# A change to a kernel

A Trainium2 kernel in raw Bass. Each change is traced through the code before it is run; then its result is given, and at the end why.

## The inputs

From the reference program:

~~~python
D_MODEL = 1024
BATCH = 1
SEQ = 256
DEPTH = 1
GRID_W = 64
CTX_LEN = 256
CHUNK = 64
GLA_HEADS = 4
GLA_DK = 64
GLA_DV = 128
GLA_GATE_RANK = 16
GLA_GATE_TAU = 16.0
RET_HEADS = 4
RET_DK = 128
RET_DV = 128
RET_GAMMA_EXP0 = 5
ROPE_BASE = 10000.0
N_EXPERTS = 16
EC_CAPACITY_FACTOR = 2
EXPERT_FF = 1408
N_ADA = 6
EPS = 1e-6
GLA_QK = GLA_HEADS * GLA_DK
GLA_V = GLA_HEADS * GLA_DV
RET_QK = RET_HEADS * RET_DK
RET_V = RET_HEADS * RET_DV
MIX_WIDTH = GLA_V + RET_V
IN_WIDTHS = (GLA_QK, GLA_QK, GLA_V, 2 * GLA_GATE_RANK, GLA_V, RET_QK, RET_QK, RET_V, RET_V)
IN_WIDTH = sum(IN_WIDTHS)
IN_SPLIT_POINTS = tuple(int(p) for p in np.cumsum(IN_WIDTHS)[:-1])
F32 = jnp.float32
DEPTH_2 = 2
D_MIX = D_MODEL
N_MIXERS = 4
GROUP_W = D_MIX // N_MIXERS
N_PARTS = 10
D_IN = N_PARTS * GROUP_W
CONV_A_K = 31
DIFF_HEADS = 4
DIFF_DQK = GROUP_W // (2 * DIFF_HEADS)
DIFF_DV = 2 * DIFF_DQK
ROPE_HALF = DIFF_DQK // 2
Q_BLOCK = 128
CHUNK_2 = 128
SG_GROUPS = 4
CONV_D_K = 3
def setup_inputs(seed=0):
    out = dict(first_inputs(seed))
    for name, value in second_inputs(seed + 1).items():
        if name != "x":
            out[name + "_2"] = value
    return out
def setup_inputs(seed=0):
    import zlib
    import numpy as np
    out = dict(_drawn_inputs(seed))
    spreads = {}
    factors = {'norm1_w': 4.676,
     'gla_gate_b': 5.121,
     'gla_norm_w': 8.0,
     'ret_norm_w': 7.799,
     'norm2_w': 5.976,
     'conv_a_b_2': 8.0,
     'ln_a_g_2': 7.263,
     'ln_a_b_2': 64.0,
     'lam_q1_2': 4.025,
     'lam_k1_2': 5.82,
     'lam_q2_2': 8.0,
     'lam_k2_2': 8.0,
     'subln_g_2': 7.027,
     'sg_ln_g_2': 7.622,
     'sg_ln_b_2': 64.0,
     'sg_b_2': 7.55,
     'norm2_g_2': 3.54}
    for name, (base, spread) in spreads.items():
        noise = np.random.default_rng([zlib.crc32(name.encode()), seed]).standard_normal(out[name].shape)
        drawn = base * np.exp(spread * noise) if base else spread * noise
        out[name] = jnp.asarray(drawn.astype(out[name].dtype))
    for name, factor in factors.items():
        out[name] = (out[name] * factor).astype(out[name].dtype)
    return out
~~~

## The kernel

This version passes the check below. Parts that the changes do not touch are left out, as marked.

~~~python
from contextlib import ExitStack
import numpy as np
import concourse.bass as bass
from concourse import mybir
F32 = mybir.dt.float32
F32R = mybir.dt.float32r
ACT = mybir.ActivationFunctionType
ALU = mybir.AluOpType
AX = mybir.AxisListType
P = 128
T = 256
N2 = 2 * T
D = 1024
KT = D // P
# ... lines 15 to 20 left out
E, CAP, FF = 16, 32, 1408
FT = FF // P
FQ = FF // 4
GW = 256
D_FF = 4096
DQ = 32
LAM_INIT = [0.8 - 0.6 * float(np.exp(-0.3 * l)) for l in range(2)]
EXP_CLAMP = 43.0
SLOT = 4096
NSLOT = 6
# ... lines 31 to 72 left out
    t2 = np.arange(2)[None, :] * P + p[:, None]
# ... lines 74 to 84 left out
    rot2 = np.zeros((P, P))
# ... lines 86 to 90 left out
    c2 = {"cos2": np.cos(ang2), "sin2": np.sin(ang2), "rot2": rot2, "ones64": (j // 64) == (i // 64)}
# ... lines 92 to 95 left out
def build(nc, ap, out):
    with ExitStack() as ctx:
        TOTAL = 52995
        big = ctx.enter_context(nc.sbuf_tensor("big", [P, TOTAL], F32))
        PB = [ctx.enter_context(nc.psum_tensor(f"bank{i}", [P, 512], F32))[:, :] for i in range(8)]
        BIG_AT = nc.sbuf_base - 4 * TOTAL
        sems = {}
        def S(name):
            if name not in sems:
                sems[name] = ctx.enter_context(nc.semaphore(name))
            return sems[name]
# ... lines 107 to 109 left out
        PERS = TOTAL - pers
        ARENA1 = 3 * SLOT
        ARENA2 = NSLOT * SLOT
        def view(off, *dims, parts=slice(0, P)):
            n = 1
            for d in dims:
                n *= d
            a = big[parts, off:off + n]
            if len(dims) == 2:
                a = a.rearrange("p (a b) -> p a b", a=dims[0])
            if len(dims) == 3:
                a = a.rearrange("p (a b c) -> p a b c", a=dims[0], b=dims[1])
            if len(dims) == 4:
                a = a.rearrange("p (a b c d) -> p a b c d", a=dims[0], b=dims[1], c=dims[2])
            return a
# ... lines 125 to 137 left out
        def c2(name, *dims):
            return view(PERS + names2["cR"][0] + C2_AT[name][0], *dims)
# ... lines 140 to 143 left out
        def v2(layer, name, *dims):
            return view(PERS + V2_BASE + layer * V2_N + V2_AT[name][0], *dims)
        assert C2_N + 2 * 4 * P + 2 * V2_N <= C1_N
        sgw = view(PERS + SW_AT, 2, 4, P)
        ident, ones, sel2 = c0("ident", P), c0("ones", P), c0("sel2", 2)
        def slot(s, *dims):
            return view(s * SLOT, *dims)
# ... lines 151 to 176 left out
        H_AT = PERS + names2["h"][0]
# ... lines 178 to 206 left out
        GLU_W, CX_W = T + 30, T + 2
# ... lines 208 to 213 left out
        qf, kf, vt, uf, sv = b4("qf", 2, N2), b4("kf", 2, N2), b4("vt", 4, GW), b4("uf", 2, N2), b4("sv", 4, GW)
        bgf, tg, tc = b4("bg", 2, N2), b4("tg", 2, N2), b4("tc", 2, N2)
        glu = b4("glu", 2, 2, GLU_W)
        cx = b4("cx", 2, 2, CX_W)
        Eb = b4("E", 2, 2, 512)
        acca, accd = view(B4["E"][0], 2, N2), view(B4["E"][0] + 1024, 2, N2)
        WT = b4("WT", 2, 512)
        s4 = b4("s4", 64)
        mix = h
        def parts32r(name, off, *dims):
            n = int(np.prod(dims))
# ... lines 225 to 252 stand in the diff
            def link(ins):
                n[0] += 1
                ins.then_inc(S(name), 1)
                eng.wait_ge(S(name), n[0])
            return link
        def bc(a, axis, shape):
            return a.unsqueeze(axis).to_broadcast(shape)
        w_in1 = ap["w_in"][0].rearrange("(k p) n -> p k n", p=P)
        def cols(w, a, n):
            return w.rearrange("(k p) n -> p k n", p=P)[:, :, a:a + n]
# ... lines 263 to 285 left out
        class Tiles:
            def __init__(self):
                self.owner = []
            def add(self, owner):
                self.owner.append(owner)
                return len(self.owner) - 1
            def emptied(self, n):
                o = self.owner[n]
                return S("tile_out_" + o), sum(1 for x in self.owner[:n + 1] if x == o)
        NORMS = [(0, 0, N2), (1, 1, T), (None, 2, T), (2, 3, N2), (3, 5, N2), (4, 4, N2), (5, 6, T), (None, 7, T)]
        def affine_no(k):
# ... lines 297 to 316 stand in the diff
        for l_ in range(2):
            PROJ2_AT.append(at)
# ... lines 319 to 323 left out
        UNIT_AT = [0, 16]
        def n_a(groups):
            return sum(t[5] == "A" for g in groups for t in g)
# ... lines 327 to 330 left out
        A_TILES_BEFORE = [n_a(proj1_tiles()), n_a(proj1_tiles()) + n_a(proj2_tiles(0))]
# ... lines 332 to 336 left out
        def _(sp):
            used = [0] * NSLOT
            freed = [(S(f"slot_free{c}"), 5) if c < 3 else None for c in range(NSLOT)]
            def load(s, dst, src, freed_by):
                if freed[s] is not None:
                    sp.wait_ge(*freed[s])
                sp.dma_start(dst, src).then_inc(S(f"slot_full{s}"), 16)
                used[s] += 1
                freed[s] = freed_by
# ... lines 346 to 363 left out
                     (S("tile_in"), PROJ1_END[-1] + 4 * (n + 1)))
            sp.wait_ge(S("tile_in"), PROJ1_END[-1] + KT)
# ... lines 366 to 368 left out
            with sp.Fori(0, E) as i:
                for q in range(12):
                    s = q % 6
                    sp.wait_ge(S(f"slot_free{s}"), free0[s] + 2 * i + q // 6 + 1)
                    if q < 4:
                        dst, src = slot(s, 2, FF), wg[i][:, 2 * q:2 * q + 2, :]
                    elif q < 8:
                        dst, src = slot(s, 2, FF), wu[i][:, 2 * q - 8:2 * q - 6, :]
                    else:
                        a, b = DOWN_T[q - 8]
                        dst, src = slot(s, b - a, D), wd[i][:, a:b, :]
                    sp.dma_start(dst, src).then_inc(S(f"slot_full{s}"), 16)
# ... lines 381 to 416 stand in the diff
        @block.gpsimd
        def _(pool):
            pool.dma_start(resid[:, :, 0:T], ap["xT"]).then_inc(S("tokens_in"), 16)
            pool.dma_start(resid[:, :, T:N2], ap["ctxT"]).then_inc(S("tokens_in"), 16)
            pool.dma_start(big[:, PERS + names2["cR"][0]:PERS + names2["cR"][0] + C1_N], ap["c1"]).then_inc(S("c1_in"), 16)
            pool.dma_start(wgz, cols(ap["w_in"][0], 1024, 32)).then_inc(S("c1_in"), 16)
            pool.dma_start(gw[0:33, :], ap["gw"]).then_inc(S("c1_in"), 16)
            pool.dma_start(wr, ap["wr"]).then_inc(S("c1_in"), 16)
            pool.wait_ge(S("h_d"), 1)
            pool.wait_ge(S("sq_a"), 1)
            pool.dma_start(resid[:, :, T:N2], ap["ctx2T"]).then_inc(S("second_in"), 16)
# ... lines 428 to 434 left out
        def _(pe):
# ... lines 436 to 441 left out
            def mm(o, l, r, start=True, stop=True):
                return nc.tensor.matmul(o, l, r, start=start, stop=stop)
            def take(s):
                pe.wait_ge(S(f"slot_full{s}"), 16 * (used[s] + 1))
# ... lines 446 to 482 left out
            def bank_free(n):
                if n >= 4:
                    s, v = tiles.emptied(n - 4)
                    pe.wait_ge(s, v)
            def project(spec, weights, src, act_view=None):
                M, N, tok_major, col, tt, owner, _, _ = spec
                n = tiles.add(owner)
                bank_free(n)
                for k in range(KT):
                    if tok_major:
                        m = mm(PB[n % 4][0:M, 0:N], src[:, k, tt * P:(tt + 1) * P], weights[:, k, col:col + N],
                               k == 0, k == KT - 1)
                    else:
                        m = mm(PB[n % 4][0:M, 0:N], weights[:, k, col:col + P], src[:, k, 0:N],
                               k == 0, k == KT - 1)
                m.then_inc(S("tile_in"), 1)
                return m
# ... lines 500 to 512 left out
                    q = tiles.add("D")
# ... lines 514 to 516 left out
                    m.then_inc(S("tile_in"), 1)
# ... lines 518 to 523 left out
                pe.wait_ge(S("tile_out_" + x), tiles.owner.count(x))
# ... lines 525 to 750 left out
            for layer in range(2):
                nf = N2 if layer == 0 else T
                k0 = 3 + 2 * layer
# ... lines 754 to 776 stand in the diff
                        m = mm(PB[2 + g // 2][(g % 2) * 64:(g % 2) * 64 + 64, x * P:(x + 1) * P],
                               sv[:, x, g * 64:(g + 1) * 64], sgw[:, layer, g, :])
                m.then_inc(S("sg_ps"), 1)
                pe.wait_ge(S("qk2_ready"), layer + 1)
                pe.wait_ge(S("mixers_done"), layer + 1)
                units = attn_units(layer)
                u0 = UNIT_AT[layer]
                def scores(u):
                    s_, qt, hh = units[u]
                    if u >= 2:
                        pe.wait_ge(S("exp_done"), u0 + u - 1)
                    a, nk = (hh % 2) * 64, 512 if s_ == 0 else 256
                    for comp in range(2):
                        r = slice(a + 32 * comp, a + 32 * comp + 32)
# ... lines 791 to 809 stand in the diff
                                          (hh // 2) * T + qt * P:(hh // 2) * T + (qt + 1) * P],
# ... lines 811 to 846 stand in the diff
                        pe.wait_ge(S("h1_ready"), 32 * layer + 8 * i + 4 * c + 4)
# ... lines 848 to 861 stand in the diff
        U_AT = {(0, 0): (5, 0), (2, 0): (5, 256), (2, 1): (6, 0), (1, 0): (7, 0), (1, 1): (7, 256), (3, 1): (4, 0)}
        @block.scalar
        def _(act):
# ... lines 865 to 867 left out
            act.sem_inc(S("h1_relu"), 4)
# ... lines 869 to 894 left out
                ins_fn().then_inc(S("tile_out_A"), 1)
# ... lines 896 to 916 left out
                        act.wait_ge(S("tile_in"), n + 1)
# ... lines 918 to 921 left out
                        i_.then_inc(S("tile_out_A"), 1)
# ... lines 923 to 999 left out
            with act.Fori(0, E) as i:
# ... lines 1001 to 1007 left out
                A(bcs, PB[7], ACT.Copy).then_inc(S("bcs_out"), 1)
                act.wait_ge(S("slot_free5"), 2 * i + 2 + 1)
                act.wait_ge(S("z_ps"), i + 1)
                A(ye, PB[6][:, 0:256], ACT.Copy).then_inc(S("ye_out"), 1)
# ... lines 1012 to 1015 left out
            FUNC = {None: ACT.Copy, "silu": ACT.Silu, "gelu": ACT.Gelu_apprx_tanh, "sigmoid": ACT.Sigmoid}
# ... lines 1017 to 1029 stand in the diff
                act.wait_ge(S("ln_var"), layer + 1)
                A(rs[:, 0:nf], rs[:, 0:nf], ACT.Sqrt).then_inc(S("ln_std"), 1)
                act.wait_ge(S("sv_var"), layer + 1)
                A(s4[:, 12:12 + nf // P], s4[:, 12:12 + nf // P], ACT.Sqrt).then_inc(S("sv_std"), 1)
# ... lines 1034 to 1038 left out
                units = attn_units(layer)
                u0 = UNIT_AT[layer]
                def exps(u):
# ... lines 1042 to 1045 left out
                    for comp in range(2):
                        i_ = A(Eb[:, u % 2, comp, 0:nk], PB[2 * (u % 2) + comp][:, 0:nk], ACT.Exp,
                               bias=s4[:, 16 + 2 * (u % 2) + comp:17 + 2 * (u % 2) + comp], scale=float(DQ) ** -0.5,
# ... lines 1049 to 1051 left out
                for u, (s_, qt, hh) in enumerate(units):
                    if u + 1 < len(units):
                        exps(u + 1)
                    nk = 512 if s_ == 0 else 256
                    act.wait_ge(S("wt_ps"), u0 + u + 1)
# ... lines 1057 to 1085 stand in the diff
        def _(dve):
# ... lines 1087 to 1093 stand in the diff
            def norm_squares(k, n):
                tt(h[:, 4:8, 0:n], resid[:, 4:8, 0:n], resid[:, 4:8, 0:n], ALU.mult).then_inc(S("sq_d"), 1)
# ... lines 1096 to 1100 left out
            def norm_rest(k, n):
                dve.wait_ge(S("ss"), k + 1)
                V.tensor_scalar(rs[:, 0:n], PB[4][:, 0:n], 1.0 / D, EPS, ALU.mult, ALU.add).then_inc(S("ms"), 1)
                dve.wait_ge(S("rms"), k + 1)
                link(V.reciprocal(rs[:, 0:n], rs[:, 0:n]))
                a, w, _ = NORMS[k]
# ... lines 1107 to 1109 left out
                if n > T:
                    layer, _, row = NORM_SETS[a]
# ... lines 1112 to 1141 left out
                        dve.wait_ge(S("tile_in"), n + 1)
# ... lines 1143 to 1145 left out
                    dve.wait_ge(S("tile_in"), n + 1)
# ... lines 1147 to 1166 left out
            dve.wait_ge(S("tile_in"), PROJ1_END[-1])
# ... lines 1168 to 1272 left out
                dve.wait_ge(S("tile_in"), n + 1)
# ... lines 1274 to 1331 left out
            for layer in range(2):
                nf = N2 if layer == 0 else T
                ns = nf // T
# ... lines 1335 to 1341 stand in the diff
                link(tt(s4[:, 24:56].rearrange("p (a b) -> p a b", a=1), lam[:, 1:2, 0, :], lam[:, 1:2, 1, :], ALU.mult))
                V.reduce_sum(s4[:, 1:2], s4[:, 24:56], AX.X).then_inc(S("lam_in"), 1)
                n = PROJ2_AT[layer]
# ... lines 1345 to 1352 stand in the diff
                            if x:
                                dve.wait_ge(S("taps"), TAPS_AT[0] - 1)
                                i_ = V.scalar_tensor_tensor(seg(acc, m), win, sc, seg(acc, m), ALU.mult, ALU.add)
                            else:
                                b_ = bias[:, m:m + 1] if bias is not None else 0.0
                                i_ = V.tensor_scalar(seg(acc, m), win, sc, b_, ALU.mult, ALU.add) if bias is not None \
                                    else V.tensor_scalar(seg(acc, m), win, sc, None, ALU.mult)
                            i_.then_inc(S("taps"), 1)
# ... lines 1361 to 1367 stand in the diff
                            tt(dst, PB[n % 4][0:M, 0:N].rearrange("p (s t) -> p s t", s=ns),
                               func[1].rearrange("p (s t) -> p s t", s=ns), ALU.mult).then_inc(S("tile_out_D"), 1)
                            d_out[0] += 1
# ... lines 1371 to 1391 stand in the diff
                link(V.reduce_sum(s4[:, 8:8 + nt], svv, AX.X))
# ... lines 1393 to 1400 left out
                tt(acca[:, :, 0:nf], acca[:, :, 0:nf], bc(rs[:, 0:nf], 1, [P, 2, nf]), ALU.mult).then_inc(S("ln_out"), 1)
                dve.wait_ge(S("sv_std"), layer + 1)
                link(V.reciprocal(s4[:, 12:12 + nt], s4[:, 12:12 + nt]))
# ... lines 1404 to 1421 stand in the diff
                    m4 = mix[:, 4 + gt, 0:nf].rearrange("p (a b) -> p a b", b=P)
# ... lines 1423 to 1427 left out
                V.tensor_copy(s4[:, 57:58], s4[:, 4:5]).then_inc(S("mixers_done"), 1)
                units = attn_units(layer)
                u0 = UNIT_AT[layer]
# ... lines 1431 to 1441 left out
                for u, (s_, qt, hh) in enumerate(units):
# ... lines 1443 to 1446 left out
                    dve.wait_ge(S("exp_done"), u0 + u + 1)
                    link(V.reciprocal(s4[:, c_:c_ + 2], s4[:, c_:c_ + 2]))
                    link(tt(s4[:, c_ + 1:c_ + 2], s4[:, c_ + 1:c_ + 2], s4[:, 4:5], ALU.mult))
# ... lines 1450 to 1455 stand in the diff
                link(i_)
                tt(tg[:, :, 0:nf], mix[:, 2:4, 0:nf], mix[:, 2:4, 0:nf], ALU.mult).then_inc(S("osq_ready"), 1)
# ... lines 1458 to 1462 left out
                link(V.reciprocal(tc[:, :, 0:nf], tc[:, :, 0:nf]))
# ... lines 1464 to 1469 stand in the diff
                        c_ = slice(s_ * T, (s_ + 1) * T)
# ... lines 1471 to 1473 left out
                for dt in range(KT):
# ... lines 1475 to 1486 stand in the diff
                        dve.wait_ge(S("h1_relu"), 32 * layer + 8 * i + n + 1 + 4)
                        tt(h1[:, c, q, 0:nf], h1[:, c, q, 0:nf], h1[:, c, q, 0:nf], ALU.mult) \
                            .then_inc(S("h1_sq"), 1)
                        return
                    for dt in (2 * q, 2 * q + 1):
                        dve.wait_ge(S(f"y_ps{c}"), 32 * layer + 8 * i + dt + 1 + 9)
                        dve.wait_ge(S("y_out"), 64 * layer + 16 * i + 8 * c + dt + 1)
                        add_residual(dt, PB[4 + dt % 4], 40).then_inc(S("y_out"), 1)
                def h1_low(i, n):
                    c, q = n // 4, n % 4
# ... lines 1497 to 1516 stand in the diff
def pack_inputs(inputs):
    I = {k: np.asarray(v) for k, v in inputs.items()}
    def fm(a):
        return np.ascontiguousarray(a.T.reshape(-1, P, a.shape[0]).transpose(1, 0, 2))
# ... lines 1521 to 1524 left out
    c0, c1, c2 = shape_constants()
# ... lines 1526 to 1568 left out
~~~

## The check

Each version is built for the chip and then run in the instruction-level simulator with its race detector on. The run must end, and the outputs must be finite and agree with the reference within bounds. A version can fail by a data race, a semaphore race, a deadlock, NaN or inf, wrong values, a read of memory that it has not written, or a refusal by the build. The simulator fills memory that was never written with NaN and refuses most reads of bytes that still belong to an earlier tile.

## Change 1, to the kernel above

~~~diff
--- before.py
+++ after.py
@@ -225,28 +225,42 @@
             a = nc.alloc_sbuf_tensor_at(name, [P, n], F32R, offset=BIG_AT + 4 * off)[:, :]
             return a.rearrange("p (a b) -> p a b", a=dims[0]) if len(dims) == 2 else a
         NWB, WU = 4, KT * P
-        h_hi = [parts32r(f"h_hi{k}", 4 * SLOT + k * N2, N2) for k in range(KT)]
+        h_hi = [parts32r(f"h_hi{k}", 3 * SLOT + k * N2, N2) for k in range(KT)]
         h_lo = [parts32r(f"h_lo{k}", H_AT + k * N2, N2) for k in range(KT)]
-        w_hi = [parts32r(f"w_hi{n}", 5 * SLOT + n * WU, WU) for n in range(NWB)]
-        w_lo = [parts32r(f"w_lo{n}", ARENA2 + n * WU, WU) for n in range(NWB)]
-        h1 = view(ARENA2 + NWB * WU, 2, 4, N2)
-        h1_lo = [parts32r(f"h1_lo{c}", ARENA2 + NWB * WU + 4 * c * N2, 4, N2) for c in range(2)]
-        h1_hi = [parts32r(f"h1_hi{c}", ARENA2 + NWB * WU + (8 + 4 * c) * N2, 4, N2) for c in range(2)]
-        assert ARENA2 + NWB * WU + 16 * N2 <= PERS and H_AT % 8 == 0
+        w_hi = [parts32r(f"w_hi{n}", 4 * SLOT + n * WU, WU) for n in range(NWB)]
+        w_lo = [parts32r(f"w_lo{n}", 5 * SLOT + n * WU, WU) for n in range(NWB)]
+        assert NWB * WU == SLOT and ARENA2 == 6 * SLOT
+        MLP_SLOT = [0, 1, 2, 6]
+        h1 = view(ARENA2 + SLOT, 2, 4, N2)
+        h1_lo = [parts32r(f"h1_lo{c}", ARENA2 + SLOT + 4 * c * N2, 4, N2) for c in range(2)]
+        h1_hi = [parts32r(f"h1_hi{c}", ARENA2 + SLOT + (8 + 4 * c) * N2, 4, N2) for c in range(2)]
+        assert ARENA2 + SLOT + 16 * N2 <= PERS and H_AT % 8 == 0
+        UNITS = 20 + KT + 4 * 16
+        LEAD = 16
+        def proj_unit(layer, j):
+            if j < 20:
+                g = j // 4
+                col = proj2_tiles(layer)[g][j % 4][3]
+                return slot(g % 3, KT, 512)[:, :, col:col + P]
+            q = j - 20
+            return slot((5 + q // 4) % 3, KT, 512)[:, :, q % 4 * P:(q % 4 + 1) * P]
         def w_unit(n):
             c, q = n // 4 % 2, n % 4
             if n < 8:
-                return slot(c, KT, 512)[:, :, q * P:(q + 1) * P]
-            return slot(2 + c, 4, D)[:, :, q * 256:(q + 1) * 256]
-        def w_split(t, n):
-            return t[n % NWB].rearrange("p (k n) -> p k n", k=KT if n < 8 else 4)
+                return slot(MLP_SLOT[c], KT, 512)[:, :, q * P:(q + 1) * P]
+            return slot(MLP_SLOT[2 + c], 4, D)[:, :, q * 256:(q + 1) * 256]
+        def w_split(t, n, k=KT):
+            return t[n % NWB].rearrange("p (k n) -> p k n", k=k)
+        def round_split(t, n):
+            return w_split(t, n, KT if n < 8 else 4)
+        def split_no(layer, j):
+            return UNITS * layer + j
         def unit_done(layer, i, n):
-            if n < 0:
-                i, n = i - 1, n + 16
             c, q = n // 4 % 2, n % 4
             if n < 8:
                 return S(f"h1_ps{c}"), 16 * layer + 4 * i + q + 2
             return S(f"y_ps{c}"), 32 * layer + 8 * i + 2 * q + 2 + 9
+        MIX_ORDER = [0, 1, 4, 5, 6, 7, 2, 3]
         mlp_loads = []
         def linker(eng, name):
             n = [0]
@@ -297,20 +311,20 @@
             return sum(1 for a, _, _ in NORMS[:k] if a is not None)
         def wide_no(k):
             return sum(1 for _, _, n in NORMS[:k] if n == N2)
-        PARTS2 = [(8, 9), (0, 1), (2, 3), (4, 5), (6, 7)]
+        PARTS2 = [(0, 1), (8, 9), (2, 3), (4, 5), (6, 7)]
         def proj2_tiles(layer):
             nf = N2 if layer == 0 else T
             def fm(col, m, owner, dst, func, n=nf):
                 return (P, n, False, col + m * P, None, owner, dst, func)
-            out = [[fm(0, m, "A", tc[:, m, 0:nf], None) for m in range(2)]
+            out = [[fm(256, m, "A", tg[:, m, 0:nf], "sigmoid") for m in range(2)]
+                   + [fm(0, m, "D", glu[:, m, 0:nf // T, 15:15 + T], ("times", tg[:, m, 0:nf], m)) for m in range(2)],
+                   [fm(0, m, "A", tc[:, m, 0:nf], None) for m in range(2)]
                    + [fm(256, m, "D", cx[:, m, 0:nf // T, 1:1 + T], ("times", tc[:, m, 0:nf], m)) for m in range(2)],
-                   [fm(256, m, "A", tg[:, m, 0:nf], "sigmoid") for m in range(2)]
-                   + [fm(0, m, "D", glu[:, m, 0:nf // T, 15:15 + T], ("times", tg[:, m, 0:nf], m)) for m in range(2)],
                    [fm(0, m, "A", qf[:, m, 0:nf], None) for m in range(2)]
                    + [fm(256, m, "A", kf[:, m, :], None, N2) for m in range(2)],
-                   [(P, 256, True, 0, x, "A", vt[:, x, :], None) for x in range(4)]
+                   [(P, 512, True, m * P, None, "A", vt[:, :, m * P:(m + 1) * P], None) for m in range(2)]
                    + [fm(256, m, "A", uf[:, m, 0:nf], "gelu") for m in range(2)],
-                   [(P, 256, True, 0, x, "A", sv[:, x, :], "gelu") for x in range(nf // P)]
+                   [(P, nf, True, m * P, None, "A", sv[:, 0:nf // P, m * P:(m + 1) * P], "gelu") for m in range(2)]
                    + [fm(256, m, "A", bgf[:, m, 0:nf], None) for m in range(2)]]
             return out
         PROJ2_AT, OUT2_AT, at = [], [], PROJ1_END[-1] + KT
@@ -381,36 +395,35 @@
             for s in range(NSLOT):
                 used[s] += 2 * E
                 freed[s] = (S(f"slot_free{s}"), free0[s] + 2 * E + 1)
+            freed[3] = freed[4] = freed[5] = None
             for layer in range(2):
-                seq = 0
-                groups = proj2_tiles(layer)
-                n = PROJ2_AT[layer]
-                for (a, b), g in zip(PARTS2, groups):
-                    n += len(g)
-                    load(seq, slot(seq, KT, 512), cols(ap["w_in_2"][layer], a * GW, 512), (S("tile_in"), n))
-                    seq = (seq + 1) % NSLOT
-                for q in range(2):
-                    load(seq, slot(seq, KT, 512), cols(ap["w_out_2"][layer], 512 * q, 512),
-                         (S("tile_in"), OUT2_AT[layer] + 4 * (q + 1)))
-                    seq = (seq + 1) % NSLOT
+                for q in range(7):
+                    if q < 5:
+                        a, b = PARTS2[q]
+                        src = cols(ap["w_in_2"][layer], a * GW, 512)
+                    else:
+                        src = cols(ap["w_out_2"][layer], 512 * (q - 5), 512)
+                    load(q % 3, slot(q % 3, KT, 512), src,
+                         (S("w_lo_ready"), split_no(layer, 4 * (q + 1)) + LEAD))
                 mlp_loads.append(used[:4])
-                for s in range(4):
+                for s in range(3):
                     sp.wait_ge(*freed[s])
+                sp.wait_ge(S("mix2_ready"), layer + 1)
+                b = split_no(layer, 28)
                 w1 = ap["mlp_w1_2"][layer].rearrange("(k p) (j n) -> j p k n", p=P, n=512)
                 w2 = ap["mlp_w2_2"][layer].rearrange("(j q p) n -> j p q n", q=4, p=P)
                 with sp.Fori(0, 4) as i:
                     for c in range(2):
-                        sp.wait_ge(S("w_lo_ready"), 64 * layer + 16 * i + 4 * c + 4)
+                        sp.wait_ge(S("w_lo_ready"), b + 16 * i + 4 * c + 4)
                         sp.dma_start(slot(c, KT, 512), w1[i * 2 + c]).then_inc(S(f"slot_full{c}"), 16)
                     for c in range(2):
-                        sp.wait_ge(S("w_lo_ready"), 64 * layer + 16 * i + 4 * c + 12)
-                        sp.dma_start(slot(2 + c, 4, D), w2[i * 2 + c]).then_inc(S(f"slot_full{2 + c}"), 16)
+                        sp.wait_ge(S("w_lo_ready"), b + 16 * i + 4 * c + 12)
+                        sp.dma_start(slot(MLP_SLOT[2 + c], 4, D), w2[i * 2 + c]).then_inc(S(f"slot_full{2 + c}"), 16)
                 for c in range(2):
                     used[c] += 4
                     used[2 + c] += 4
-                    freed[c] = (S("w_lo_ready"), 64 * (layer + 1) + 4 * c + 4)
-                    freed[2 + c] = (S("w_lo_ready"), 64 * (layer + 1) + 4 * c + 12)
-                    freed[4 + c] = (S("y_ps1"), 32 * (layer + 1) + 9)
+                for s in range(3):
+                    freed[s] = (S("w_lo_ready"), b + 64 + 4 * s + 4)
             sp.wait_ge(S("final"), 1)
             sp.dma_start(out, resid[:, :, 0:T]).then_inc(S("stored"), 16)
             sp.wait_ge(S("stored"), 16)
@@ -754,23 +767,48 @@
                 norm(k0, N2)
                 pe.wait_ge(S("h_a"), affine_no(k0) + 1)
                 pe.wait_ge(S("h_d"), wide_no(k0) + 1)
-                seq = 0
-                for group in proj2_tiles(layer):
-                    take(seq)
-                    for spec in group:
-                        project(spec, slot(seq, KT, 512), h)
-                    used[seq] += 1
-                    seq = (seq + 1) % NSLOT
-                for x in ("A", "D"):
-                    pe.wait_ge(S("tile_out_" + x), tiles.owner.count(x))
-                mm(PB[4], c2("rot2", P), qf[:, :, 0:T]).then_inc(S("rope2_ps"), 1)
-                mm(PB[5], c2("rot2", P), kf[:, :, 0:T]).then_inc(S("rope2_ps"), 1)
-                for r in range(2):
+                def layer_norm_sums(r):
                     pe.wait_ge(S("ln_in"), 2 * layer + r + 1)
                     for m_ in range(2):
                         src = acca if r == 0 else tg
                         m = mm(PB[6][:, 0:nf], ones, src[:, m_, 0:nf], m_ == 0, m_ == 1)
                     m.then_inc(S("ln_ps"), 1)
+                def split_product(o, st, mv, first, last):
+                    mm(o, st[0], mv[0], first, False)
+                    mm(o, st[1], mv[0], False, False)
+                    return mm(o, st[0], mv[1], False, last)
+                def w_parts(n, k, kts=KT, m=0):
+                    return tuple(w_split(t, n, kts)[:, k, m * P:(m + 1) * P] for t in (w_hi, w_lo))
+                def unit_product(j, n, tok_major, owner, tokens):
+                    t = tiles.add(owner)
+                    bank_free(t)
+                    pe.wait_ge(S("w_lo_ready"), split_no(layer, j + 1) + LEAD)
+                    o = PB[t % 4]
+                    if tok_major:
+                        for tt in range(n // P):
+                            for k in range(KT):
+                                m = split_product(o[:, tt * P:(tt + 1) * P],
+                                                  (h_hi[k][:, tt * P:(tt + 1) * P], h_lo[k][:, tt * P:(tt + 1) * P]),
+                                                  w_parts(j, k), k == 0, k == KT - 1)
+                    else:
+                        for k in range(KT):
+                            if tokens is not None:
+                                pe.wait_ge(S("h_split"), tokens + k + 1)
+                            m = split_product(o[:, 0:n], w_parts(j, k), (h_hi[k][:, 0:n], h_lo[k][:, 0:n]),
+                                              k == 0, k == KT - 1)
+                    m.then_inc(S("tile_in"), 1)
+                for g, group in enumerate(proj2_tiles(layer)):
+                    if g == 4:
+                        pe.wait_ge(S("tile_out_A"), A_TILES_BEFORE[layer] + n_a(proj2_tiles(layer)[:3]))
+                        mm(PB[4], c2("rot2", P), qf[:, :, 0:T]).then_inc(S("rope2_ps"), 1)
+                        mm(PB[5], c2("rot2", P), kf[:, :, 0:T]).then_inc(S("rope2_ps"), 1)
+                        layer_norm_sums(0)
+                    for x, (_, n, tok_major, _, _, owner, _, _) in enumerate(group):
+                        if g == 4 and x == 2:
+                            layer_norm_sums(1)
+                        unit_product(4 * g + x, n, tok_major, owner, 24 * layer if 4 * g + x == 0 else None)
+                for x in ("A", "D"):
+                    pe.wait_ge(S("tile_out_" + x), tiles.owner.count(x))
                 pe.wait_ge(S("svn_ready"), layer + 1)
                 for g in range(4):
                     for x in range(nf // P):
@@ -791,19 +829,9 @@
                         m = mm(PB[2 * (u % 2) + comp][:, 0:nk], qf[r, hh // 2, s_ * T + qt * P:s_ * T + (qt + 1) * P],
                                kf[r, hh // 2, N2 - nk:N2])
                     m.then_inc(S("asc_ps"), 1)
-                scores(0)
-                scores(1)
-                for u, (s_, qt, hh) in enumerate(units):
+                def weigh_values(u):
+                    s_, qt, hh = units[u]
                     nkt = 4 if s_ == 0 else 2
-                    pe.wait_ge(S("w_ready"), u0 + u + 1)
-                    if u >= 2:
-                        pe.wait_ge(S("wt_ready"), u0 + u - 1)
-                    for kt in range(nkt):
-                        m = nc.tensor.transpose(PB[4 + u % 2][:, kt * P:(kt + 1) * P],
-                                                Eb[:, u % 2, 0, kt * P:(kt + 1) * P], ident)
-                    m.then_inc(S("wt_ps"), 1)
-                    if u + 2 < len(units):
-                        scores(u + 2)
                     pe.wait_ge(S("wt_ready"), u0 + u + 1)
                     for kt in range(nkt):
                         m = mm(PB[6 + s_][(hh % 2) * 64:(hh % 2) * 64 + 64,
@@ -811,36 +839,43 @@
                                vt[:, 4 - nkt + kt, hh * 64:(hh + 1) * 64], WT[:, u % 2, kt * P:(kt + 1) * P],
                                kt == 0, kt == nkt - 1)
                     m.then_inc(S("pv_ps"), 1)
+                scores(0)
+                scores(1)
+                for u, (s_, qt, hh) in enumerate(units):
+                    if u + 2 < len(units):
+                        scores(u + 2)
+                    pe.wait_ge(S("w_ready"), u0 + u + 1)
+                    if u >= 2:
+                        pe.wait_ge(S("wt_ready"), u0 + u - 1)
+                    for kt in range(4 if s_ == 0 else 2):
+                        m = nc.tensor.transpose(PB[4 + u % 2][:, kt * P:(kt + 1) * P],
+                                                Eb[:, u % 2, 0, kt * P:(kt + 1) * P], ident)
+                    m.then_inc(S("wt_ps"), 1)
+                    if u:
+                        weigh_values(u - 1)
+                weigh_values(len(units) - 1)
                 pe.wait_ge(S("osq_ready"), layer + 1)
                 for m_ in range(2):
                     m = mm(PB[m_][:, 0:nf], c2("ones64", P), tg[:, m_, 0:nf])
                 m.then_inc(S("oss_ps"), 1)
-                pe.wait_ge(S("mix2_ready"), layer + 1)
-                for q in range(2):
-                    take(seq)
-                    for m_ in range(4):
-                        project((P, nf, False, m_ * P, None, "D", None, None), slot(seq, KT, 512), mix)
-                    used[seq] += 1
-                    seq = (seq + 1) % NSLOT
+                pe.wait_ge(S("h_split"), 24 * layer + 16)
+                for q in range(KT):
+                    unit_product(20 + q, nf, False, "D", None)
                 pe.wait_ge(S("tile_out_D"), tiles.owner.count("D"))
                 norm(k0 + 1, nf)
                 pe.wait_ge(S("h_a"), affine_no(k0 + 1) + 1)
                 if nf == N2:
                     pe.wait_ge(S("h_d"), wide_no(k0 + 1) + 1)
-                pe.wait_ge(S("h_split"), KT * (layer + 1))
-                def split_product(o, wa, k, m, hi, lo, first, last):
-                    wh, wl = (w_split(t, wa)[:, k, m * P:(m + 1) * P] for t in (w_hi, w_lo))
-                    mm(o, wh, hi, first, False)
-                    mm(o, wl, hi, False, False)
-                    return mm(o, wh, lo, False, last)
+                pe.wait_ge(S("h_split"), 24 * (layer + 1))
+                b = split_no(layer, 28) + LEAD
                 with pe.Fori(0, 4) as i:
                     for c in range(2):
                         for q in range(4):
                             n = 4 * c + q
-                            pe.wait_ge(S("w_lo_ready"), 64 * layer + 16 * i + n + 17)
+                            pe.wait_ge(S("w_lo_ready"), b + 16 * i + n + 1)
                             pe.wait_ge(S("h1_relu"), 32 * layer + 8 * i + n + 1)
                             for k in range(KT):
-                                m = split_product(PB[q][:, 0:nf], n, k, 0, h_hi[k][:, 0:nf], h_lo[k][:, 0:nf],
+                                m = split_product(PB[q][:, 0:nf], w_parts(n, k), (h_hi[k][:, 0:nf], h_lo[k][:, 0:nf]),
                                                   k == 0, k == KT - 1)
                             m.then_inc(S(f"h1_ps{c}"), 1)
                     for c in range(2):
@@ -848,14 +883,12 @@
                         for dt in range(KT):
                             n = 8 + 4 * c + dt // 2
                             if dt % 2 == 0:
-                                pe.wait_ge(S("w_lo_ready"), 64 * layer + 16 * i + n + 17)
+                                pe.wait_ge(S("w_lo_ready"), b + 16 * i + n + 1)
                             pe.wait_ge(S("y_out"), 64 * layer + 16 * i + 8 * c + dt + 1)
                             for q in range(4):
-                                m = split_product(PB[4 + dt % 4][:, 0:nf], n, q, dt % 2, h1_hi[c][:, q, 0:nf],
-                                                  h1_lo[c][:, q, 0:nf], q == 0, q == 3)
+                                m = split_product(PB[4 + dt % 4][:, 0:nf], w_parts(n, q, 4, dt % 2),
+                                                  (h1_hi[c][:, q, 0:nf], h1_lo[c][:, q, 0:nf]), q == 0, q == 3)
                             m.then_inc(S(f"y_ps{c}"), 1)
-                for s in range(4):
-                    used[s] += 4
                 pe.wait_ge(S("y_out"), 64 * (layer + 1) + 4)
             norm(7, T)
         NORM_SETS = [(0, 0, 8), (0, 1, 32), (1, 3, 8), (1, 5, 32), (2, 4, 8), (2, 6, 32)]
@@ -1017,13 +1050,35 @@
             for layer in range(2):
                 nf = N2 if layer == 0 else T
                 k0 = 3 + 2 * layer
+                def w_high(j):
+                    if j % 4 == 0:
+                        s = j // 4 % 3 if j < 28 else 0
+                        loads = mlp_loads[layer][s] - (7 - s + 2) // 3 + j // 12 if j < 28 else mlp_loads[layer][0]
+                        act.wait_ge(S(f"slot_full{s}"), 16 * (loads + 1))
+                    if j >= NWB:
+                        act.wait_ge(S("tile_in"), PROJ2_AT[layer] + j - NWB + 1)
+                    A(w_split(w_hi, j), proj_unit(layer, j) if j < 28 else w_unit(j - 28), ACT.Copy) \
+                        .then_inc(S("w_hi_ready"), 1)
+                def h_high(tiles_):
+                    for k in tiles_:
+                        A(h_hi[k][:, 0:nf], h[:, k, 0:nf], ACT.Copy).then_inc(S("h_hi_ready"), 1)
+                for j in range(NWB):
+                    w_high(j)
                 norm(k0)
+                act.wait_ge(S("h_d"), wide_no(k0) + 1)
+                link(A(s4[:, 58:59], s4[:, 58:59], ACT.Copy))
+                for k in range(KT):
+                    A(h_hi[k], h[:, k, :], ACT.Copy).then_inc(S("h_hi_ready"), 1)
                 n = PROJ2_AT[layer]
                 for group in proj2_tiles(layer):
-                    for M, N, _, _, _, owner, dst, func in group:
+                    for M, N, tok_major, _, _, owner, dst, func in group:
                         if owner == "A":
                             act.wait_ge(S("tile_in"), n + 1)
-                            A(dst, PB[n % 4][0:M, 0:N], FUNC[func]).then_inc(S("tile_out_A"), 1)
+                            src = PB[n % 4][0:M, 0:N]
+                            if tok_major:
+                                src = src.rearrange("p (t n) -> p t n", n=P)
+                            A(dst, src, FUNC[func]).then_inc(S("tile_out_A"), 1)
+                        w_high(n - PROJ2_AT[layer] + NWB)
                         n += 1
                 act.wait_ge(S("lam_in"), layer + 1)
                 A(s4[:, 2:4], s4[:, 0:2], ACT.Exp).then_inc(S("lam_exp"), 1)
@@ -1057,29 +1112,39 @@
                     if u >= 2:
                         act.wait_ge(S("pv_ps"), u0 + u - 1)
                     A(WT[:, u % 2, 0:nk], PB[4 + u % 2][:, 0:nk], ACT.Copy).then_inc(S("wt_ready"), 1)
+                    if u < 6:
+                        h_high(MIX_ORDER[u:u + 1])
                 act.wait_ge(S("o_ms"), layer + 1)
                 A(tc[:, :, 0:nf], tc[:, :, 0:nf], ACT.Sqrt).then_inc(S("o_rms"), 1)
+                act.wait_ge(S("mix2_ready"), layer + 1)
+                h_high(MIX_ORDER[6:])
+                for q in range(KT):
+                    w_high(20 + q + NWB)
                 act.wait_ge(S("tile_out_D"), D_TILES_AFTER_OUT[layer])
                 norm(k0 + 1)
                 if nf == N2:
                     act.wait_ge(S("h_d"), wide_no(k0 + 1) + 1)
                 link(A(s4[:, 58:59], s4[:, 58:59], ACT.Copy))
-                for k in range(KT):
-                    A(h_hi[k][:, 0:nf], h[:, k, 0:nf], ACT.Copy).then_inc(S("h_hi_ready"), 1)
-                with act.Fori(0, 4) as i:
+                h_high(range(KT))
+                def mlp_round(i, last):
                     for n in range(16):
-                        if n % 4 == 0:
-                            s = n // 4
-                            act.wait_ge(S(f"slot_full{s}"), 16 * (mlp_loads[layer][s] + 1) + i * 16)
-                        act.wait_ge(*unit_done(layer, i, n - NWB))
-                        if 4 <= n < 12:
-                            c, q = (n - 4) // 4, n % 4
-                            act.wait_ge(*unit_done(layer, i - 1, 11 + 4 * c))
+                        c, q = n // 4, n % 4
+                        act.wait_ge(*unit_done(layer, i, n))
+                        if n < 8:
+                            act.wait_ge(S(f"y_ps{c}"), 32 * layer + 8 * i + 9)
                             A(h1[:, c, q, 0:nf], PB[q][:, 0:nf], ACT.Relu).then_inc(S("h1_relu"), 1)
-                        A(w_split(w_hi, n), w_unit(n), ACT.Copy).then_inc(S("w_hi_ready"), 1)
-                        if 4 <= n < 12:
-                            act.wait_ge(S("h1_sq"), 32 * layer + 8 * i + n - 4 + 1)
+                        if n < 12 or not last:
+                            m, r = (n + NWB) % 16, i + (n >= 12)
+                            if m % 4 == 0:
+                                s = m // 4
+                                act.wait_ge(S(f"slot_full{s}"), 16 * (mlp_loads[layer][s] + 1) + r * 16)
+                            A(round_split(w_hi, m), w_unit(m), ACT.Copy).then_inc(S("w_hi_ready"), 1)
+                        if n < 8:
+                            act.wait_ge(S("h1_sq"), 32 * layer + 8 * i + n + 1)
                             A(h1_hi[c][:, q, 0:nf], h1[:, c, q, 0:nf], ACT.Copy).then_inc(S("h1_hi_ready"), 1)
+                with act.Fori(0, 3) as i:
+                    mlp_round(i, False)
+                mlp_round(3, True)
                 act.wait_ge(S("y_out"), 64 * (layer + 1) + 4)
             norm(7)
         @block.vector
@@ -1087,7 +1152,7 @@
             link = linker(dve, "dve_chain")
             V = nc.vector
             credit(dve, ["gu_ready", "acc_done", "selg_ready"])
-            dve.sem_inc(S("w_lo_ready"), 16)
+            dve.sem_inc(S("w_lo_ready"), LEAD)
             dve.sem_inc(S("y_out"), 4)
             def tt(o, a, b, op):
                 return V.tensor_tensor(o, a, b, op)
@@ -1335,7 +1400,19 @@
                 k0 = 3 + 2 * layer
                 V.memset(glu, 0.0)
                 link(V.memset(cx, 0.0))
+                def w_low(j):
+                    dve.wait_ge(S("w_hi_ready"), split_no(layer, j + 1))
+                    tt(w_split(w_lo, j), proj_unit(layer, j) if j < 28 else w_unit(j - 28),
+                       w_split(w_hi, j).bitcast(F32), ALU.subtract).then_inc(S("w_lo_ready"), 1)
+                def h_low(tiles_, before, n_):
+                    for x, k in enumerate(tiles_):
+                        dve.wait_ge(S("h_hi_ready"), 24 * layer + before + x + 1)
+                        tt(h_lo[k][:, 0:n_], h[:, k, 0:n_], h_hi[k][:, 0:n_].bitcast(F32), ALU.subtract) \
+                            .then_inc(S("h_split"), 1)
+                for j in range(NWB):
+                    w_low(j)
                 norm(k0)
+                h_low(range(KT), 0, N2)
                 lam = v2(layer, "lam", 2, 2, DQ)
                 link(tt(s4[:, 24:56].rearrange("p (a b) -> p a b", a=1), lam[:, 0:1, 0, :], lam[:, 0:1, 1, :], ALU.mult))
                 link(V.reduce_sum(s4[:, 0:1], s4[:, 24:56], AX.X))
@@ -1345,8 +1422,8 @@
                 a_out = A_TILES_BEFORE[layer]
                 def seg(t, m):
                     return t[:, m, 0:nf].rearrange("p (s t) -> p s t", s=ns)
-                def taps(src, acc, w, width, bias):
-                    for x in range(width):
+                def taps(src, acc, w, first, last, bias):
+                    for x in range(first, last):
                         for m in range(2):
                             win = src[:, m, 0:ns, x:x + T]
                             sc = w[:, m, x:x + 1]
@@ -1361,7 +1438,7 @@
                             TAPS_AT[0] += 1
                     dve.wait_ge(S("taps"), TAPS_AT[0])
                 for g, group in enumerate(proj2_tiles(layer)[:2]):
-                    for M, N, _, _, _, owner, dst, func in group:
+                    for x, (M, N, _, _, _, owner, dst, func) in enumerate(group):
                         if owner == "D":
                             dve.wait_ge(S("tile_in"), n + 1)
                             dve.wait_ge(S("tile_out_A"), a_out)
@@ -1371,21 +1448,38 @@
                         else:
                             a_out += 1
                         n += 1
+                        w_low(4 * g + x + NWB)
+                        if g:
+                            taps(glu, acca, v2(layer, "caw", 2, 31), 3 * x, 3 * x + 3, v2(layer, "cab", 2))
                     dve.wait_ge(S("tile_out_D"), d_out[0])
-                    if g == 0:
-                        taps(cx, accd, v2(layer, "cdw", 2, 3), 3, None)
-                    else:
-                        taps(glu, acca, v2(layer, "caw", 2, 31), 31, v2(layer, "cab", 2))
+                for j in range(8, 15):
+                    w_low(j + NWB)
+                    taps(glu, acca, v2(layer, "caw", 2, 31), 3 * j - 12, min(3 * j - 9, 31), None)
+                w_low(15 + NWB)
+                taps(cx, accd, v2(layer, "cdw", 2, 3), 0, 3, None)
+                w_low(16 + NWB)
                 V.tensor_copy(s4[:, 56:57], s4[:, 0:1]).then_inc(S("ln_in"), 1)
-                dve.wait_ge(S("tile_out_A"), A_TILES_BEFORE[layer] + n_a(proj2_tiles(layer)))
                 dve.wait_ge(S("ln_ps"), 2 * layer + 1)
                 for m_ in range(2):
                     i_ = V.scalar_tensor_tensor(acca[:, m_, 0:nf], PB[6][:, 0:nf], -1.0 / GW, acca[:, m_, 0:nf],
                                                 ALU.mult, ALU.add)
                 link(i_)
                 tt(tg[:, :, 0:nf], acca[:, :, 0:nf], acca[:, :, 0:nf], ALU.mult).then_inc(S("ln_in"), 1)
+                w_low(17 + NWB)
+                for x, src in enumerate((qf, kf)):
+                    dve.wait_ge(S("rope2_ps"), 2 * layer + x + 1)
+                    t2 = tc[:, :, 0:T]
+                    link(tt(t2, PB[4 + x][:, :].rearrange("p (a b) -> p a b", a=2), bc(c2("sin2", T), 1, [P, 2, T]), ALU.mult))
+                    link(tt(src[:, :, 0:T], src[:, :, 0:T], bc(c2("cos2", T), 1, [P, 2, T]), ALU.mult))
+                    i_ = tt(src[:, :, 0:T], src[:, :, 0:T], t2, ALU.add)
+                    if x == 0:
+                        link(i_)
+                i_.then_inc(S("qk2_ready"), 1)
                 dve.wait_ge(S("ln_ps"), 2 * layer + 2)
                 V.tensor_scalar(rs[:, 0:nf], PB[6][:, 0:nf], 1.0 / GW, EPS, ALU.mult, ALU.add).then_inc(S("ln_var"), 1)
+                dve.wait_ge(S("tile_out_A"), A_TILES_BEFORE[layer] + n_a(proj2_tiles(layer)[:4]) + 2)
+                w_low(18 + NWB)
+                w_low(19 + NWB)
                 nt = nf // P
                 svv = sv[:, 0:nt, :]
                 tmp = tg[:, :, :].rearrange("p a (b c) -> p (a b) c", c=GW)[:, 0:nt, :]
@@ -1404,18 +1498,10 @@
                 link(tt(svv, svv, bc(s4[:, 12:12 + nt], 2, [P, nt, GW]), ALU.mult))
                 link(tt(svv, svv, bc(v2(layer, "sglng", GW), 1, [P, nt, GW]), ALU.mult))
                 tt(svv, svv, bc(v2(layer, "sglnb", GW), 1, [P, nt, GW]), ALU.add).then_inc(S("svn_ready"), 1)
-                for x, src in enumerate((qf, kf)):
-                    dve.wait_ge(S("rope2_ps"), 2 * layer + x + 1)
-                    t2 = tc[:, :, 0:T]
-                    link(tt(t2, PB[4 + x][:, :].rearrange("p (a b) -> p a b", a=2), bc(c2("sin2", T), 1, [P, 2, T]), ALU.mult))
-                    link(tt(src[:, :, 0:T], src[:, :, 0:T], bc(c2("cos2", T), 1, [P, 2, T]), ALU.mult))
-                    i_ = tt(src[:, :, 0:T], src[:, :, 0:T], t2, ALU.add)
-                    if x == 0:
-                        link(i_)
-                i_.then_inc(S("qk2_ready"), 1)
                 dve.wait_ge(S("lam_exp"), layer + 1)
                 link(tt(s4[:, 4:5], s4[:, 3:4], s4[:, 2:3], ALU.subtract))
                 link(V.tensor_scalar(s4[:, 4:5], s4[:, 4:5], LAM_INIT[layer], None, ALU.subtract))
+                dve.wait_ge(S("tile_out_A"), A_TILES_BEFORE[layer] + n_a(proj2_tiles(layer)))
                 tt(mix[:, 6:8, 0:nf], accd[:, :, 0:nf], bgf[:, :, 0:nf], ALU.mult)
                 dve.wait_ge(S("sg_ps"), layer + 1)
                 for gt in range(2):
@@ -1450,6 +1536,8 @@
                     e1, e2 = Eb[:, u % 2, 0, 0:nk], Eb[:, u % 2, 1, 0:nk]
                     link(V.tensor_scalar(e1, e1, s4[:, c_:c_ + 1], None, ALU.mult))
                     V.scalar_tensor_tensor(e1, e2, s4[:, c_ + 1:c_ + 2], e1, ALU.mult, ALU.add).then_inc(S("w_ready"), 1)
+                    if 1 <= u < 7:
+                        h_low(MIX_ORDER[u - 1:u], KT + u - 1, nf)
                 dve.wait_ge(S("pv_ps"), u0 + len(units))
                 for s_ in range(ns):
                     i_ = V.tensor_copy(mix[:, 2:4, s_ * T:(s_ + 1) * T], PB[6 + s_][:, :].rearrange("p (a b) -> p a b", a=2))
@@ -1464,6 +1552,7 @@
                 link(tt(mix[:, 2:4, 0:nf], mix[:, 2:4, 0:nf], tc[:, :, 0:nf], ALU.mult))
                 V.tensor_scalar(mix[:, 2:4, 0:nf], mix[:, 2:4, 0:nf], v2(layer, "subg", 1), 1.0 - LAM_INIT[layer],
                                 ALU.mult, ALU.mult).then_inc(S("mix2_ready"), 1)
+                h_low(MIX_ORDER[6:], KT + 6, nf)
                 n = OUT2_AT[layer]
                 def add_residual(dt, bank, row):
                     for s_ in range(ns):
@@ -1475,12 +1564,10 @@
                     dve.wait_ge(S("tile_in"), n + dt + 1)
                     add_residual(dt, PB[(n + dt) % 4], 16).then_inc(S("tile_out_D"), 1)
                     d_out[0] += 1
+                    w_low(20 + dt + NWB)
                 dve.wait_ge(S("tile_out_D"), d_out[0])
                 norm(k0 + 1)
-                for k in range(KT):
-                    dve.wait_ge(S("h_hi_ready"), KT * layer + k + 1)
-                    tt(h_lo[k][:, 0:nf], h[:, k, 0:nf], h_hi[k][:, 0:nf].bitcast(F32), ALU.subtract) \
-                        .then_inc(S("h_split"), 1)
+                h_low(range(KT), 2 * KT, nf)
                 def take_unit(i, n):
                     c, q = n // 4 % 2, n % 4
                     if n < 8:
@@ -1497,20 +1584,19 @@
                     dve.wait_ge(S("h1_hi_ready"), 32 * layer + 8 * i + n + 1)
                     tt(h1_lo[c][:, q, 0:nf], h1[:, c, q, 0:nf], h1_hi[c][:, q, 0:nf].bitcast(F32), ALU.subtract) \
                         .then_inc(S("h1_ready"), 1)
-                def mlp_round(i, first):
+                def mlp_round(i, last):
                     for n in range(16):
-                        if n >= 4 or not first:
-                            take_unit(i if n >= 4 else i - 1, (n - 4) % 16)
-                        dve.wait_ge(S("w_hi_ready"), 64 * layer + 16 * i + n + 1)
-                        tt(w_split(w_lo, n), w_unit(n), w_split(w_hi, n).bitcast(F32), ALU.subtract) \
-                            .then_inc(S("w_lo_ready"), 1)
-                        if 4 <= n < 12:
-                            h1_low(i, n - 4)
-                mlp_round(0, True)
-                with dve.Fori(1, 4) as i:
+                        take_unit(i, n)
+                        if n < 12 or not last:
+                            m = (n + NWB) % 16
+                            dve.wait_ge(S("w_hi_ready"), split_no(layer, 28) + 16 * i + n + NWB + 1)
+                            tt(round_split(w_lo, m), w_unit(m), round_split(w_hi, m).bitcast(F32), ALU.subtract) \
+                                .then_inc(S("w_lo_ready"), 1)
+                        if n < 8:
+                            h1_low(i, n)
+                with dve.Fori(0, 3) as i:
                     mlp_round(i, False)
-                for n in range(12, 16):
-                    take_unit(3, n)
+                mlp_round(3, True)
                 dve.wait_ge(S("y_out"), 64 * (layer + 1) + 4)
             norm(7).then_inc(S("final"), 1)
     return
~~~

### Trace

1. The hunks, in order:
- Layout: `h_hi` moves to `3 * SLOT`, `w_hi` to `4 * SLOT`, `w_lo` to `5 * SLOT`. MLP slot 3 becomes slot 6 at `ARENA2`, `h1` and `h1_lo` start at `ARENA2 + SLOT`, and `h1_hi` follows them. `proj_unit`, `split_no`, `UNITS` = 92 and `LEAD` = 16 are new.
- `PARTS2` and `proj2_tiles`: the glu group comes first; `vt` and `sv` become two tiles each.
- Sync queue: seven loads per layer over slots 0 to 2, freed by `w_lo_ready`; an added wait on `mix2_ready`.
- Tensor queue: `unit_product` with split operands, rope and `layer_norm_sums` moved into the loop over the groups, attention reordered, output projection on split units.
- Scalar queue: `w_high`, `h_high`, the MLP loop rewritten as `mlp_round`.
- Vector queue: `w_low`, `h_low`, taps in pieces, rope moved earlier, rewritten `mlp_round`.

2. Layout. `h_hi` takes 8 * 512 = 4096 columns, one slot exactly. `w_hi` and `w_lo` each take 4 * 1024 = 4096. Slot 6 covers `ARENA2` to `ARENA2 + 4096`. `h1` takes 2 * 4 * 512 = 4096, `h1_hi` the next 4096. The end is `ARENA2 + 12288`, the same as before, so the asserts keep holding.

3. Tile counts. Each group now has four tiles: 2 A + 2 D, 2 A + 2 D, 4 A, 2 + 2 A, 2 + 2 A. That is 20 units, matching `j < 20` in `proj_unit`. Units 0 to 3 read slot 0, 4 to 7 slot 1, 8 to 11 slot 2, 12 to 15 slot 0, 16 to 19 slot 1. Output units 20 to 23 read slot 5 % 3 = 2 and 24 to 27 slot 0. Loads q = 0 to 6 go to q % 3, in agreement.

4. Does the scalar queue wait for the right load? `(7 - s + 2) // 3` gives 3, 2, 2 for s = 0, 1, 2, the number of loads to each slot. `j // 12` gives the ordinal: j = 12 gives 1, j = 24 gives 2. For j = 28 the count is `mlp_loads[layer][0] + 1`, the first MLP load. This closes.

5. Can a projection load overwrite weights still being split? Load q = 3 waits for `w_lo_ready` >= `4 + LEAD` = 20 in layer 0. The counter starts at 16, so four splits are complete, and each `w_low(j)` follows `w_hi_ready` for the same unit. Both readers of slot 0 are done. The last MLP reuse of slots 0, 1, 2 is freed at b + 68, b + 72, b + 76, which with the lead of 16 is b + 52, b + 56, b + 60 splits, exactly round 3's groups. This closes.

6. Does the first slot 6 load hit live mixer data? It follows `sp.wait_ge(S("mix2_ready"), layer + 1)`, and `mix2_ready` comes after the vector queue has waited for all `pv_ps` and the norm products. The order of the buffers in `B4` is left out, so the exact overlap is not settled here.

7. Taps. Group 1 does 0 to 11 in four calls of three. j = 8 starts at 12, and j = 14 does 30 to `min(33, 31)`. The total is 31, with bias only used at x = 0. The glu tiles are ordered by `tile_out_D` after group 0. This closes.

8. The ring of four weight buffers. `w_high(j)` for j >= 4 waits for `tile_in` at `PROJ2_AT[layer] + j - NWB + 1`. So `w_high(4)` needs unit 0 finished, `w_high(12)` unit 8, and `w_high(20)` unit 16. In the scalar loop `w_high(n - PROJ2_AT[layer] + NWB)` stands at tile 16 for j = 20, after a further `tile_in` wait for tile 16 itself, since its owner is A.

9. The tensor queue near unit 16. At `g == 4`, before the loop that issues units 16 to 19, stand the rope products and `layer_norm_sums(0)`. That call executes `pe.wait_ge(S("ln_in"), 2 * layer + r + 1)`, which is 1 in layer 0. Unit 16 is issued only after it.

10. Who raises `ln_in` to 1? The vector queue, with `V.tensor_copy(s4[:, 56:57], s4[:, 0:1]).then_inc(S("ln_in"), 1)`. Before it stand `w_low(15 + NWB)`, the `cx` taps and `w_low(16 + NWB)`. Is the last one able to finish without unit 16? `w_low(20)` runs `dve.wait_ge(S("w_hi_ready"), split_no(layer, j + 1))`, that is 21 in layer 0.

11. Count `w_hi_ready`. The four initial calls give 4. Tiles 0 to 15 give j = 4 to 19, so 20 in all. The 21st comes from `w_high(20)`, which by step 8 waits for the `tile_in` of unit 16. For comparison, `w_low(19)` needs 20 and passes after unit 15.

12. Could a credit break this? The only lead added here is `dve.sem_inc(S("w_lo_ready"), LEAD)`, on another semaphore. The old vector code waited for `w_hi_ready` at exactly `64 * layer + 16 * i + n + 1`, the count without a lead. `tile_in` is likewise waited for as n + 1 when a bank is read. `ln_in` keeps its old wait values and its first increment is the copy in step 10. Nothing supplies the missing count.

13. The cycle is closed: tensor waits for `ln_in` 1 before unit 16; vector waits for `w_hi_ready` 21 before raising `ln_in`; scalar waits for unit 16 before raising `w_hi_ready` to 21. The Trainium skill page on debugging hangs names an unsatisfiable set of semaphore waits as a usual cause of a kernel hang.

14. Is there an earlier failure on the way to unit 16? The split products pair float32r with float32r. Token-major units finish each 128-column accumulation before starting the next in the bank, which the Trainium skill's PSUM page permits, as nothing is then added to the earlier columns. Slot 4 is rewritten by `w_high(0)` after the scalar queue passed `slot_free5` at 2 * 15 + 3 = 33, the last expert's down projection if `free0[5]` is 0; its value is left out. No earlier fault is established.

15. Weighing: the three-engine cycle is met in layer 0, before the fifth projection group, on every schedule. The slot 6 reuse and the MLP rounds would come only afterwards. The forecast is a deadlock.

Verdict before the run: it deadlocks (chance of passing: 3 in 100).

### Result

The version deadlocked.

~~~text
DeadlockException: Deadlock detected!
simulate(): machine quiescent with 23 timeline(s) still parked — deadlock:
  core 0 I-2388: parked on SemWait { wait: SyncWait { sync_type: semaphore, id: 193, ant_name: Some("ln_in"), wait_mode: sem_ge_imm, wait_value: Some(1), wait_reg: None }, receive_overhead_ns: 29 }
  core 0 I-267: parked on SemWait { wait: SyncWait { sync_type: semaphore, id: 114, ant_name: Some("w_lo_ready"), wait_mode: sem_ge_imm, wait_value: Some(44), wait_reg: None }, receive_overhead_ns: 0 }
  core 0 I-5620: parked on SemWait { wait: SyncWait { sync_type: semaphore, id: 107, ant_name: Some("tile_in"), wait_mode: sem_ge_imm, wait_value: Some(60), wait_reg: None }, receive_overhead_ns: 8 }
  core 0 I-6991: parked on SemWait { wait: SyncWait { sync_type: semaphore, id: 229, ant_name: Some("w_hi_ready"), wait_mode: sem_ge_imm, wait_value: Some(21), wait_reg: None }, receive_overhead_ns: 7 }
[cut]
~~~

## Trying a fix

Step 13 names the cycle. The vector queue is parked at `w_hi_ready` 21 in `w_low(16 + NWB)`, the tensor queue at `ln_in` 1, and the scalar queue at `tile_in` 60, unit 16's tile. Raising `ln_in` before that split removes the vector edge.

~~~diff
--- before.py
+++ after.py
@@ -1458,6 +1458,6 @@
                 w_low(15 + NWB)
                 taps(cx, accd, v2(layer, "cdw", 2, 3), 0, 3, None)
+                V.tensor_copy(s4[:, 56:57], s4[:, 0:1]).then_inc(S("ln_in"), 1)
                 w_low(16 + NWB)
-                V.tensor_copy(s4[:, 56:57], s4[:, 0:1]).then_inc(S("ln_in"), 1)
                 dve.wait_ge(S("ln_ps"), 2 * layer + 1)
                 for m_ in range(2):
~~~

Unit 16 needs only `w_low(16)`, already done, so after `ln_in` 1 it can finish and let `w_high(20)` run. Unit 17 stands before `layer_norm_sums(1)`, so `w_low(21)` closes too. Split order and all counts stay the same. The risk is a second fault in code never reached: the buffer overlap at slot 6, attention order or the MLP rounds. Their printed counts agree, so a pass is likely. Chance of passing: 80 in 100.

The patched version passed the check.

The pass confirms that no queue needs split 21 before the first `ln_in` increment. The swap cures the cycle, adds no wait and gives up nothing of the change; `w_low(17 + NWB)` already stands behind the second increment. "Unit 16 needs only `w_low(16)`" is too narrow: `bank_free` also waits for tile 12's copy. The slot 6 overlap and the MLP rounds ran clean here, but the patched version was not run on a chip.

## Why change 1 failed

The deciding rule is that an in-order queue must not wait for work that another queue starts only after a signal the first queue raises later. It comes from the code's own waits. Before the change, the Tensor queue issued every input projection of a layer before the sums, and the Vector queue had no projection splits. On a chip the waits could not be met either, and the Trainium skill page on debugging hangs names unsatisfiable semaphore waits as a cause (not run).

The trace in hindsight. The forecast was right. Steps 9 to 11 decided it and hold: the wait for `ln_in` 1, the wait for `w_hi_ready` 21 and the 20 increments available all recount. Step 8's wait for unit 16 fits the printed `tile_in` value if `PROJ2_AT[0]` is 43, which left-out lines set. Step 12 calls the lead on `w_lo_ready` added, but the line it replaces gave the same 16; its finding that nothing supplies the missing count holds. Step 6 left the order of `B4` open, and step 14 the value of `free0[5]`. The failing run never reached slot 6 or the MLP rounds; the patched version ran through both and showed no second fault.

To carry over. When weight preparation for later units is interleaved with other work on an in-order queue, check for each preparation which finished unit its buffer needs, and whether that unit's issue waits for a signal that the same queue raises only afterwards.
